# A change to a kernel

A Trainium2 kernel in Tile. Each change is traced through the code before it is run; then its result is given, and at the end why.

## The inputs

From the reference program:

~~~python
D_MODEL = 4096
BATCH = 1
SEQ = 256
DEPTH = 1
MIX_WIDTH = D_MODEL
NSA_WIDTH = D_MODEL // 2
GM_WIDTH = D_MODEL // 4
MEM_WIDTH = D_MODEL // 4
DH = 128
N_HEADS_NSA = NSA_WIDTH // DH
HEADS_PER_GROUP = 4
N_KV = N_HEADS_NSA // HEADS_PER_GROUP
KV_WIDTH = N_KV * DH
N_BRANCH = 3
CMP_LEN = 32
CMP_STRIDE = 16
SLC_BLOCK = 64
SLC_RATIO = SLC_BLOCK // CMP_STRIDE
TOP_N = 16
WINDOW = 512
Q_BLOCK = 128
CHUNK = 128
GM_GROUPS = 4
GM_DG = GM_WIDTH // GM_GROUPS
MEM_LEN = 256
MEM_HEADS = 4
MEM_DH = MEM_WIDTH // MEM_HEADS
LN_EPS = 1e-5
SPLIT_SIZES = (NSA_WIDTH,
               KV_WIDTH, KV_WIDTH,
               KV_WIDTH, KV_WIDTH,
               KV_WIDTH, KV_WIDTH,
               N_HEADS_NSA * N_BRANCH,
               NSA_WIDTH,
               GM_WIDTH, GM_WIDTH, GM_WIDTH,
               MEM_WIDTH, MEM_WIDTH)
IN_WIDTH = 2 * NSA_WIDTH + 6 * KV_WIDTH + N_HEADS_NSA * N_BRANCH + 3 * GM_WIDTH + 2 * MEM_WIDTH
_first_inputs = setup_inputs
~~~

The reference program's inputs, by name, type and shape:

~~~text
x: float32 [1, 256, 4096]
mem: float32 [1, 256, 4096]
w_in: float32 [4096, 12336]
w_cmp_k1: float32 [4096, 128]
w_cmp_k2: float32 [128, 128]
w_cmp_v1: float32 [4096, 128]
w_cmp_v2: float32 [128, 128]
pe_cmp_k: float32 [32, 128]
pe_cmp_v: float32 [32, 128]
gm_ln_g: float32 [1024]
gm_ln_b: float32 [1024]
w_spatial: float32 [4, 128, 128]
b_spatial: float32 [4, 128]
w_mem_kv: float32 [4096, 2048]
w_out: float32 [4096, 4096]
ln_g: float32 [4096]
ln_b: float32 [4096]
~~~

## The kernel

This version passes the check below.

~~~python
import heapq
from contextlib import ExitStack
import concourse.bass as bass
import concourse.tile as tile
from concourse import mybir
from concourse.masks import make_identity
from concourse._compat import with_exitstack
F32 = mybir.dt.float32
F32R = mybir.dt.float32r
AF = mybir.ActivationFunctionType
OP = mybir.AluOpType
AX = mybir.AxisListType
P = 128
D_MODEL = 4096
SEQ = 256
NT = SEQ // P
KT = D_MODEL // P
DH = 128
HEADS = 16
HG = 4
KV = 4
N_CMP = 15
CMP_STRIDE = 16
CMP_LEN = 32
GM_GROUPS = 4
LN_EPS = 1e-5
ZD = 5
W1, W2 = 4, 4
ALPHA = 2.0 ** 0.25
SCALE = DH ** -0.5
MSCALE = 256 ** -0.5
FAR = 1e30
GELU_C = 0.7978845608028654
GELU_A = 0.044715
O_Q, O_KC, O_VC, O_KS, O_VS, O_KW, O_VW, O_GATE = 0, 2048, 2560, 3072, 3584, 4096, 4608, 5120
O_ZN, O_U, O_V, O_ZG, O_QM, O_ZM = 5168, 7216, 8240, 9264, 10288, 11312
def slope(h):
    return 2.0 ** (-8.0 * (h + 1) / HEADS)
def bcast_rows(ap, n):
    return bass.AP(tensor=ap.tensor, offset=ap.offset, ap=[[0, P], [1, n]])
@with_exitstack
def decoder_layer(ctx: ExitStack, tc: tile.TileContext, x, mem, w_in, w_cmp_k1, w_cmp_k2, w_cmp_v1,
                  w_cmp_v2, pe_cmp_k, pe_cmp_v, gm_ln_g, gm_ln_b, w_spatial, b_spatial, w_mem_kv,
                  w_out, ln_g, ln_b, out):
    nc = tc.nc
    x2, mem2, out2 = x[0], mem[0], out[0]
    const = ctx.enter_context(tc.tile_pool(name="const", bufs=1))
    pages = ctx.enter_context(tc.tile_pool(name="pages", bufs=18))
    wp = ctx.enter_context(tc.tile_pool(name="wp", bufs=3))
    work = ctx.enter_context(tc.tile_pool(name="work", bufs=2))
    psum = ctx.enter_context(tc.tile_pool(name="psum", bufs=4, space=bass.MemoryType.PSUM))
    ctx.enter_context(tc.manual_schedule())
    def page(dtype, name):
        return pages.tile([P, 2048], dtype, name=name, tag="pg")
    def side_bank(name):
        return psum.tile([P, 512], F32, name=name, tag="sd", bufs=3)
    queue, seq, now = [], [0], [0]
    def later(fn, delay=1, cost=0.0):
        seq[0] += 1
        heapq.heappush(queue, (now[0] + delay, seq[0], cost, fn))
    def chain(items):
        items = [it if len(it) == 3 else (1,) + it for it in items]
        def go(i):
            items[i][2]()
            if i + 1 < len(items):
                later(lambda: go(i + 1), *items[i + 1][:2])
        later(lambda: go(0), *items[0][:2])
    BUDGET = 1.1
    def run_side():
        spent, kept = 0.0, []
        while queue and queue[0][0] <= now[0]:
            ready, s, cost, fn = heapq.heappop(queue)
            if cost and spent and spent + cost > BUDGET:
                kept.append((ready, s, cost, fn))
                continue
            spent += cost
            fn()
        for k in kept:
            heapq.heappush(queue, k)
    zeros = const.tile([P, 32], F32, name="zeros")
    nc.vector.memset(zeros, 0.0)
    def warm_up(n):
        ps = side_bank("ps_warm")
        for _ in range(n):
            nc.tensor.matmul(ps[:32, :P], zeros, zeros[:, 0:1].to_broadcast([P, P]), start=True, stop=True)
    ident = const.tile([P, P], F32, name="ident")
    make_identity(nc, ident)
    eps = const.tile([P, 1], F32, name="eps")
    nc.gpsimd.memset(eps, LN_EPS)
    dist = const.tile([P, SEQ], F32, name="dist")
    nc.gpsimd.iota(dist, pattern=[[-1, SEQ]], base=P, channel_multiplier=1,
                   allow_small_or_imprecise_dtypes=True)
    nc.gpsimd.affine_select(dist, dist, pattern=[[-1, SEQ]], base=P, channel_multiplier=1,
                            compare_op=OP.is_ge, fill=FAR)
    distc = const.tile([P, NT, N_CMP], F32, name="distc")
    nc.gpsimd.iota(distc, pattern=[[P, NT], [-CMP_STRIDE, N_CMP]], base=1 - CMP_LEN,
                   channel_multiplier=1, allow_small_or_imprecise_dtypes=True)
    nc.gpsimd.affine_select(distc, distc, pattern=[[P, NT], [-CMP_STRIDE, N_CMP]], base=1 - CMP_LEN,
                            channel_multiplier=1, compare_op=OP.is_ge, fill=FAR)
    maskc = const.tile([P, NT, N_CMP], F32, name="maskc")
    nc.gpsimd.memset(maskc, 1.0)
    nc.gpsimd.affine_select(maskc, maskc, pattern=[[P, NT], [-CMP_STRIDE, N_CMP]], base=1 - CMP_LEN,
                            channel_multiplier=1, compare_op=OP.is_ge, fill=0.0)
    alibic = const.tile([P, NT, HEADS, N_CMP], F32, name="alibic")
    def build_alibic():
        for h in range(HEADS):
            nc.vector.tensor_scalar_mul(alibic[:, :, h, :], distc, -slope(h))
    fst = const.tile([P, NT, 8, 6], F32, name="fst")
    lnc = const.tile([P, NT, 35], F32R, name="lnc")
    mv = const.tile([P, NT, 5], F32, name="mv")
    nc.gpsimd.memset(lnc.bitcast(F32), 0.0)
    nc.gpsimd.memset(lnc[:, :, 2:35:32].bitcast(F32), 1.0)
    gates = const.tile([P, NT, HEADS * 3], F32, name="gates")
    kcT = const.tile([P, KV, N_CMP], F32, name="kcT")
    vcn = const.tile([N_CMP, 2, KV * DH], F32R, name="vcn")
    wsT = const.tile([P, GM_GROUPS, P], F32, name="wsT")
    bT = const.tile([P, GM_GROUPS], F32, name="bT")
    fold = const.tile([P, 2, KV * N_CMP], F32, name="fold")
    idv = ident.rearrange("p (s g c) -> p s g c", s=2, g=KV)
    for a in range(2):
        nc.vector.tensor_tensor(fold[:, a].rearrange("p (g j) -> p g j", g=KV), idv[:, 0, :, a:a + N_CMP],
                                idv[:, 1, :, a:a + N_CMP], op=OP.add)
    peT = const.tile([P, 2, CMP_LEN], F32, name="peT")
    w2 = const.tile([P, 2, DH], F32, name="w2")
    def load_small():
        pe = work.tile([P, 2, 512], F32, name="pe", tag="nat")
        ws = work.tile([P, 2, 512], F32, name="ws", tag="nat")
        wsv = ws[:, 0, :].rearrange("p (g s) -> p g s", g=GM_GROUPS)
        for k, (dst, src) in enumerate((
                (w2[:, 0, :], w_cmp_k2), (w2[:, 1, :], w_cmp_v2), (pe[:CMP_LEN, 0, :DH], pe_cmp_k),
                (pe[:CMP_LEN, 1, :DH], pe_cmp_v), (pe[:GM_GROUPS, 0, DH:2 * DH], b_spatial),
                (wsv, w_spatial.rearrange("g t s -> t g s")))):
            later(lambda dst=dst, src=src: nc.sync.dma_start(dst, src), k + 1)
        later(lambda: nc.gpsimd.affine_select(wsv, wsv, pattern=[[0, GM_GROUPS], [-1, P]], base=0,
                                              channel_multiplier=1, compare_op=OP.is_ge, fill=0.0), 8)
        def t1():
            ps = side_bank("ps_small")
            nc.tensor.transpose(ps[:, 0:CMP_LEN], pe[:CMP_LEN, 0, :DH], ident[:CMP_LEN, :CMP_LEN])
            nc.tensor.transpose(ps[:, 32:32 + CMP_LEN], pe[:CMP_LEN, 1, :DH], ident[:CMP_LEN, :CMP_LEN])
            nc.tensor.transpose(ps[:, 64:64 + GM_GROUPS], pe[:GM_GROUPS, 0, DH:2 * DH],
                                ident[:GM_GROUPS, :GM_GROUPS])
            later(lambda: (nc.vector.tensor_copy(peT.rearrange("p a l -> p (a l)"), ps[:, 0:64]),
                           nc.vector.tensor_copy(bT, ps[:, 64:64 + GM_GROUPS])))
        def t2():
            ps = side_bank("ps_ws")
            for g in range(GM_GROUPS):
                nc.tensor.transpose(ps[:, g * P:(g + 1) * P], wsv[:, g, :], ident)
            later(lambda: nc.scalar.activation(wsT.rearrange("p g t -> p (g t)"), ps, AF.Copy))
        later(t1, 9, 0.3)
        later(t2, 11, 0.5)
    def split_from(src, hi, lo):
        nc.scalar.activation(hi, src, AF.Copy)
        nc.vector.tensor_tensor(lo, src, hi.bitcast(F32), op=OP.subtract)
    def product3(out, w, m, start, stop):
        nc.tensor.matmul(out, w[0], m[1], start=start, stop=False)
        nc.tensor.matmul(out, w[1], m[0], start=False, stop=False)
        nc.tensor.matmul(out, w[0], m[0], start=False, stop=stop)
    def load_rows(src, kg, name):
        t = work.tile([P, NT, 512], F32, name=name, tag="nat")
        nc.sync.dma_start(t, src[:, kg * 512:(kg + 1) * 512].rearrange("(t p) d -> p t d", p=P))
        return t
    def transposed_group(nat, pg, name, steps_between, halves=(0, 1)):
        pv = pg.rearrange("p (b s t) -> p b s t", b=4, s=2)
        def half(i):
            ps = side_bank(name)
            for b in range(2):
                for t in range(NT):
                    c = (2 * i + b) * P
                    nc.tensor.transpose(ps[:, b * SEQ + t * P:b * SEQ + (t + 1) * P],
                                        nat[:, t, c:c + P], ident)
            pb = ps.rearrange("p (b t) -> p b t", b=2)
            def evac():
                split_from(pb, pv[:, 2 * i:2 * i + 2, 0, :], pv[:, 2 * i:2 * i + 2, 1, :])
            if steps_between:
                later(evac)
            else:
                evac()
        if steps_between:
            chain([(0.45, lambda: half(0)), (0.45, lambda: half(1))])
        else:
            for i in halves:
                half(i)
    class Chunk:
        def __init__(self, w, col, width, ops, order, done, name, sums=None, scale=1.0):
            self.w, self.col, self.width, self.ops = w, col, width, ops
            self.order, self.done, self.name = order, done, name
            self.sums, self.scale = sums, scale
            self.acc = []
    chunks = []
    memp = [None] * 8
    xp = [None] * 8
    yp = {}
    def x_op(kt, part, t, src):
        return src[kt // 4][:, ((kt % 4) * 2 + part) * SEQ + t * P:((kt % 4) * 2 + part) * SEQ + (t + 1) * P]
    natural = list(range(KT))
    def add(w, col, width, src, done, name, order=natural):
        chunks.append(Chunk(w, col, width, src, order, done, name))
    def add_T(w, col, src, sums, done, name, scale=1.0):
        chunks.append(Chunk(w, col, 512, src, natural, done, name, sums, scale))
    def sum_block(c, b):
        a, dst = c.acc[b], c.sums(b)
        t = work.tile([P, 512], F32, name="rest", tag="y")[:, :SEQ]
        nc.scalar.activation(t, a[:, SEQ:], AF.Copy, scale=c.scale)
        nc.vector.scalar_tensor_tensor(dst, a[:, :SEQ], c.scale, t, op0=OP.mult, op1=OP.add)
    def buffer_T(name):
        t = [None]
        def sums(b):
            if b == 0:
                t[0] = work.tile([P, 4, SEQ], F32, name=name, tag="nat")
            return t[0][:, b]
        return t, sums
    kmT = [None]
    vm = [None]
    def add_km(j):
        t, sums = buffer_T("km")
        def done(c):
            if j == 0:
                kmT[0] = [page(F32R, "kmT").rearrange("p (b t) -> p b t", b=8) for _ in range(2)]
            for i in range(2):
                b = slice(4 * j + 2 * i, 4 * j + 2 * i + 2)
                split_from(t[0][:, 2 * i:2 * i + 2], kmT[0][0][:, b], kmT[0][1][:, b])
        add_T(w_mem_kv, 512 * j, memp, sums, done, f"km{j}")
    def done_vm(j):
        def f(c):
            if j == 0:
                vm[0] = [page(F32R, "vm").rearrange("p (t n) -> p t n", t=NT) for _ in range(2)]
            for i in range(NT):
                n = slice(j * 512, (j + 1) * 512)
                split_from(c.acc[i], vm[0][0][:, i, n], vm[0][1][:, i, n])
        return f
    def add_z(col, dst, name):
        t, sums = buffer_T("z")
        def done(c):
            d = dst()
            def sig(b):
                nc.scalar.activation(d[:, b], t[0][:, b], AF.Sigmoid)
                later(lambda: nc.vector.tensor_tensor(d[:, b], t[0][:, b], d[:, b], op=OP.mult))
            later(lambda: sig(slice(0, 2)), ZD)
            later(lambda: sig(slice(2, 4)), ZD + 1)
        add_T(w_in, col, xp, sums, done, name)
    zmT, qmT = [None] * 2, [None] * 2
    def add_zm(j):
        def dst():
            if j == 0:
                zmT[0] = page(F32, "zmT").rearrange("p (j b t) -> p j b t", j=2, b=4)
            return zmT[0][:, j]
        add_z(O_ZM + 512 * j, dst, f"zm{j}")
    def y_page(first, name):
        pg = page(F32R, name)
        yp[first // 4] = pg
        return pg.rearrange("p (b s t) -> p b s t", b=4, s=2)
    def gated(ps, z, dst, lo_dst, name):
        y = work.tile([P, 512], F32, name=name, tag="y")
        nc.vector.tensor_tensor(y.rearrange("p (b t) -> p b t", b=z.shape[1]), ps, z, op=OP.mult)
        yv = y.rearrange("p (b t) -> p b t", b=z.shape[1])
        later(lambda: split_from(yv, dst, lo_dst))
    def add_qm(j):
        t, sums = buffer_T("qm")
        def done(c):
            qmT[j] = page(F32R, "qmT").rearrange("p (b s t) -> p b s t", b=4, s=2)
            for i in range(2):
                b = slice(2 * i, 2 * i + 2)
                split_from(t[0][:, b], qmT[j][:, b, 0], qmT[j][:, b, 1])
            later(lambda: mem_attention(j), 1)
        add_T(w_in, O_QM + 512 * j, xp, sums, done, f"qm{j}", MSCALE)
    def mem_attention(j):
        yv = y_page(24 + 4 * j, f"y_mem{j}")
        prob, pT, ops = {}, {}, []
        def scores(t):
            ps = side_bank("ps_ms")
            for hh in range(2):
                for b in range(2):
                    blk = 2 * hh + b
                    product3(ps[:, hh * SEQ:(hh + 1) * SEQ],
                             [qmT[j][:, blk, s, t * P:(t + 1) * P] for s in range(2)],
                             [kmT[0][s][:, 4 * j + blk, :] for s in range(2)], b == 0, b == 1)
            def soft():
                nm = work.tile([P, 8], F32, name="nm", tag="st", bufs=6)
                nc.vector.tensor_reduce(nm[:, 0:2], ps.rearrange("p (h m) -> p h m", h=2), axis=AX.X,
                                        op=OP.max, negate=True)
                pr = work.tile([P, 512], F32, name="pm", tag="sm", bufs=5)
                prob[t] = pr
                def exps():
                    for hh in range(2):
                        nc.scalar.activation(pr[:, hh * SEQ:(hh + 1) * SEQ], ps[:, hh * SEQ:(hh + 1) * SEQ], AF.Exp,
                                             bias=nm[:, hh:hh + 1], accum_out=nm[:, 2 + hh:3 + hh])
                def norm():
                    nc.vector.reciprocal(nm[:, 4:6], nm[:, 2:4])
                    for hh in range(2):
                        nc.vector.tensor_scalar_mul(pr[:, hh * SEQ:(hh + 1) * SEQ],
                                                    pr[:, hh * SEQ:(hh + 1) * SEQ], nm[:, 4 + hh:5 + hh])
                later(exps)
                later(norm, 2)
            later(soft)
        def trans(hh):
            ps = side_bank("ps_mt")
            for m in range(2):
                for t in range(NT):
                    nc.tensor.transpose(ps[:, m * SEQ + t * P:m * SEQ + (t + 1) * P],
                                        prob[t][:, hh * SEQ + m * P:hh * SEQ + (m + 1) * P], ident)
            pt = work.tile([P, 2, 512], F32R, name="pTm", tag="pT", bufs=2)
            pT[hh] = pt
            later(lambda: split_from(ps, pt[:, 0], pt[:, 1]))
        def pv(hh):
            ps = side_bank("ps_mo")
            for b in range(2):
                for m in range(2):
                    n = ((2 * j + hh) * 2 + b) * P
                    product3(ps[:, b * SEQ:(b + 1) * SEQ], [vm[0][s][:, m, n:n + P] for s in range(2)],
                             [pT[hh][:, s, m * SEQ:(m + 1) * SEQ] for s in range(2)], m == 0, m == 1)
            later(lambda: gated(ps.rearrange("p (b t) -> p b t", b=2), zmT[0][:, j, 2 * hh:2 * hh + 2, :],
                                yv[:, 2 * hh:2 * hh + 2, 0, :], yv[:, 2 * hh:2 * hh + 2, 1, :], "ym"))
        chain([(1.3, lambda: scores(0)), (1.3, lambda: scores(1)), (4, 0.45, lambda: trans(0)),
               (0.45, lambda: trans(1)), (1.3, lambda: pv(0)), (1.3, lambda: pv(1))])
    def add_cmp(which):
        t, sums = buffer_T("c")
        def done(c):
            blk = []
            def half(a):
                pe = peT[:, which, a * CMP_STRIDE:(a + 1) * CMP_STRIDE]
                u = work.tile([P, 4, SEQ], F32, name="cpe", tag="nat") if a == 0 else t[0]
                blk.append(page(F32R, f"blk{which}").rearrange("p (s n) -> p s n", s=2))
                nc.vector.tensor_tensor(u.rearrange("p g (j l) -> p (g j) l", l=CMP_STRIDE),
                                        t[0].rearrange("p g (j l) -> p (g j) l", l=CMP_STRIDE),
                                        pe[:, None, :].to_broadcast([P, 64, CMP_STRIDE]), op=OP.add)
                uv = u.rearrange("p g t -> p (g t)")
                later(lambda: split_from(uv, blk[a][:, 0], blk[a][:, 1]))
            half(0)
            later(lambda: half(1))
            later(lambda: compress(which, blk), 2)
        add_T(w_in, (O_KC, O_VC)[which], xp, sums, done, ("kc", "vc")[which])
    def compress(which, blk):
        w1d = (w_cmp_k1, w_cmp_v1)[which]
        acc, w1, w1s, osb = [None], {}, {}, [None]
        def load(i):
            w1[i] = page(F32, "w1").rearrange("p (l h) -> p l h", h=P)
            nc.sync.dma_start(w1[i], w1d[i * 2048:(i + 1) * 2048, :].rearrange("(l p) h -> p l h", p=P))
        def parts(i, j):
            if j == 0:
                w1s[i] = page(F32R, "w1s").rearrange("p (l s h) -> p l s h", s=2, h=P)
            l = slice(4 * j, 4 * j + 4)
            k = slice((8 * i + 4 * j) % 16, (8 * i + 4 * j) % 16 + 4)
            split_from(w1[i // 2][:, k], w1s[i][:, l, 0], w1s[i][:, l, 1])
        def mm(i):
            if i == 0:
                acc[0] = side_bank("ps_h")
            for l in range(8 * i, 8 * i + 8):
                a, r = divmod(l, CMP_STRIDE)
                rows = blk[a].rearrange("p s (c l) -> p (s c) l", l=CMP_STRIDE)[:, :, r]
                nc.tensor.matmul(acc[0][:, a * 256:(a + 1) * 256], rows, w1s[i][:, l % 8].rearrange("p s h -> p (s h)"),
                                 start=(r == 0), stop=(r == CMP_STRIDE - 1))
        def out():
            osb[0] = work.tile([P, 512], F32, name="osb", tag="y")
            nc.scalar.activation(osb[0], acc[0], AF.Copy)
        def add():
            acc[0] = side_bank("ps_h2")
            for q in range(4):
                nc.tensor.matmul(acc[0][:, :n], osb[0][:, q * P:(q + 1) * P], fold[:, q // 2], start=(q == 0),
                                 stop=(q == 3))
        n = KV * N_CMP
        t = work.tile([P, 2, n], F32, name="gelu", tag="gelu", bufs=1)
        def gelu():
            nc.scalar.activation(t[:, 0, :], acc[0][:, :n], AF.Copy)
            nc.vector.tensor_tensor(t[:, 1, :], t[:, 0, :], t[:, 0, :], op=OP.mult)
            nc.vector.tensor_tensor(t[:, 1, :], t[:, 1, :], t[:, 0, :], op=OP.mult)
            nc.vector.scalar_tensor_tensor(t[:, 1, :], t[:, 1, :], GELU_A, t[:, 0, :], op0=OP.mult, op1=OP.add)
            nc.scalar.activation(t[:, 1, :], t[:, 1, :], AF.Tanh, scale=GELU_C)
        def gelu2():
            nc.vector.tensor_scalar(t[:, 1, :], t[:, 1, :], 1.0, 0.5, op0=OP.add, op1=OP.mult)
            nc.vector.tensor_tensor(t[:, 1, :], t[:, 1, :], t[:, 0, :], op=OP.mult)
        def second():
            ps = side_bank("ps_c2")
            if which == 0:
                nc.tensor.matmul(ps[:, :n], w2[:, 0, :], t[:, 1, :], start=True, stop=True)
                later(lambda: nc.vector.tensor_copy(kcT.rearrange("p g j -> p (g j)"), ps[:, :n]))
            else:
                for g in range(KV):
                    nc.tensor.matmul(ps[:N_CMP, g * DH:(g + 1) * DH], t[:, 1, g * N_CMP:(g + 1) * N_CMP],
                                     w2[:, 1, :], start=True, stop=True)
                later(lambda: split_from(ps[:N_CMP, :], vcn[:, 0], vcn[:, 1]))
        load(0)
        load(1)
        later(lambda: parts(0, 0), 1)
        later(lambda: parts(0, 1), 2)
        items = [(4, 0, lambda: None)]
        for i in range(4):
            if i < 3:
                items.append((0, 0, lambda i=i: parts(i + 1, 0)))
            items.append((0, 0.9, lambda i=i: mm(i)))
            if i < 3:
                items.append((1, 0, lambda i=i: parts(i + 1, 1)))
                items.append((1, 0, lambda: None))
        chain(items + [(0, out), (0.4, add), (0, gelu), (0, lambda: None), (0, gelu2), (0.4, second)])
    kswT, vsw = [None], [None]
    def add_k(br):
        def sums(b):
            if kswT[0] is None:
                kswT[0] = page(F32, "kswT").rearrange("p (g r t) -> p g r t", g=KV, r=2)
            return kswT[0][:, b, br, :]
        add_T(w_in, (O_KS, O_KW)[br], xp, sums, lambda c: None, ("ks", "kw")[br])
    def done_v(br, lo, hi, src=0):
        def f(c):
            if vsw[0] is None:
                vsw[0] = [page(F32R, "vsw").rearrange("p (r t n) -> p r t n", r=2, t=NT) for _ in range(2)]
            for i in range(NT):
                split_from(c.acc[i][:, src:src + hi - lo], vsw[0][0][:, br, i, lo:hi], vsw[0][1][:, br, i, lo:hi])
        return f
    def done_vg(c):
        done_v(1, 280, 512)(c)
        for i in range(NT):
            nc.vector.tensor_copy(gates[:, i, :], c.acc[i][:, 232:280])
        later(lambda: nc.scalar.activation(gates, gates, AF.Sigmoid), 2)
    zq = {}
    def add_zn(g):
        def dst():
            zq[g] = page(F32, f"zq{g}").rearrange("p (a h t) -> p a h t", a=2, h=HG)
            return zq[g][:, 0]
        add_z(O_ZN + 512 * g, dst, f"zn{g}")
    def add_q(g):
        add_T(w_in, O_Q + 512 * g, xp, lambda b: zq[g][:, 1, b], lambda c: nsa(g), f"q{g}", SCALE)
    def nsa(g):
        yv = y_page(4 * g, f"y_nsa{g}")
        zT, qT = zq[g][:, 0], zq[g][:, 1]
        a, b = (nsa_block(g, t, yv, zT, qT) for t in range(NT))
        items = [a["cmp"], b["cmp"]] + a["scores"] + b["scores"][:3] + a["norm"] + a["out"]
        items += b["scores"][3:] + b["norm"] + b["out"]
        chain(items)
    def nsa_block(g, t, yv, zT, qT):
        nk = (t + 1) * P
        d = dist[:, SEQ - nk:]
        hu = 2 - t
        s = work.tile([P, 64], F32, name="coef", tag="coef", bufs=4)
        pc = work.tile([P, HG, 16], F32, name="pc", tag="pc", bufs=4)
        pcv = pc[:, :, :N_CMP]
        probs, pT, o = {}, {}, [None]
        def cmp_scores():
            ps = side_bank("ps_sc")
            for h in range(HG):
                nc.tensor.matmul(ps[:, h * N_CMP:(h + 1) * N_CMP], qT[:, h, t * P:(t + 1) * P], kcT[:, g, :],
                                 start=True, stop=True)
            def soft():
                nc.vector.tensor_tensor(pcv, ps[:, :HG * N_CMP].rearrange("p (h j) -> p h j", h=HG),
                                        alibic[:, t, 4 * g:4 * g + 4, :], op=OP.add)
                nc.vector.tensor_reduce(s[:, 48:52], pcv, axis=AX.X, op=OP.max, negate=True)
                nc.vector.tensor_tensor(pcv, pcv, s[:, 48:52, None].to_broadcast([P, HG, N_CMP]), op=OP.add)
            def fin():
                nc.vector.tensor_tensor(pcv, pcv, maskc[:, t, None, :].to_broadcast([P, HG, N_CMP]), op=OP.mult)
                nc.vector.tensor_reduce(s[:, 0:12:3], pcv, axis=AX.X, op=OP.add)
            later(soft, 1)
            later(lambda: nc.scalar.activation(pcv, pcv, AF.Exp), 2)
            later(fin, 3)
        def scores(u):
            ps = side_bank("ps_s")
            p = work.tile([P, hu, 2, nk], F32, name="p", tag="sm", bufs=5)
            psv = ps.rearrange("p (h r k) -> p h r k", h=hu, r=2)
            for i in range(hu):
                h = hu * u + i
                probs[h] = p[:, i]
                nc.tensor.matmul(psv[:, i], qT[:, h, t * P:(t + 1) * P], kswT[0][:, g, :, :nk], start=True, stop=True)
            def soft():
                for i in range(hu):
                    nc.vector.scalar_tensor_tensor(p[:, i], d[:, None, :].to_broadcast([P, 2, nk]),
                                                   -slope(4 * g + hu * u + i), psv[:, i], op0=OP.mult, op1=OP.add)
                nc.vector.tensor_reduce(s[:, 24 + 2 * hu * u:24 + 2 * hu * (u + 1)],
                                        p.rearrange("p h r k -> p (h r) k"), axis=AX.X, op=OP.max, negate=True)
            def exps():
                for i in range(hu):
                    h = hu * u + i
                    for r in range(2):
                        nc.scalar.activation(p[:, i, r], p[:, i, r], AF.Exp,
                                             bias=s[:, 24 + 2 * h + r:25 + 2 * h + r],
                                             accum_out=s[:, 3 * h + 1 + r:3 * h + 2 + r])
            later(soft, 1)
            later(exps, 2)
        def coefs():
            nc.vector.tensor_scalar_max(s[:, 0:12], s[:, 0:12], 1e-30)
            nc.vector.reciprocal(s[:, 12:24], s[:, 0:12])
            nc.vector.tensor_tensor(s[:, 12:24], s[:, 12:24], gates[:, t, 12 * g:12 * g + 12], op=OP.mult)
            nc.vector.tensor_tensor(pcv, pcv, s[:, 12:24:3, None].to_broadcast([P, HG, N_CMP]), op=OP.mult)
        def weigh(h):
            for r in range(2):
                nc.vector.tensor_scalar_mul(probs[h][:, r], probs[h][:, r], s[:, 13 + 3 * h + r:14 + 3 * h + r])
        def trans(r, kb):
            ps = side_bank("ps_pt")
            n = P if r < 2 else N_CMP
            for h in range(HG):
                src = probs[h][:, r, kb * P:(kb + 1) * P] if r < 2 else pcv[:, h]
                nc.tensor.transpose(ps[:n, h * P:(h + 1) * P], src, ident)
            pt = work.tile([P, 2, 512], F32R, name="pT", tag="pT", bufs=2)
            pT[r, kb] = pt[:n]
            later(lambda: split_from(ps[:n], pt[:n, 0], pt[:n, 1]))
        terms = [(2, 0)] + [(r, kb) for kb in range(t + 1) for r in range(2)]
        def pv(i):
            r, kb = terms[i]
            if i == 0:
                o[0] = side_bank("ps_o")
            d = slice(g * DH, (g + 1) * DH)
            w = [vcn[:, s, d] if r == 2 else vsw[0][s][:, r, kb, d] for s in range(2)]
            product3(o[0], w, [pT[r, kb][:, s] for s in range(2)], i == 0, i == len(terms) - 1)
            if i == len(terms) - 1:
                later(lambda: gated(o[0].rearrange("p (b t) -> p b t", b=HG), zT[:, :, t * P:(t + 1) * P],
                                    yv[:, :, 0, t * P:(t + 1) * P], yv[:, :, 1, t * P:(t + 1) * P], "yn"))
        out = [(1, 0.45, lambda: trans(*terms[0])), (0, 0.45, lambda: trans(*terms[1]))]
        for i in range(len(terms)):
            out.append((1, 0.65, lambda i=i: pv(i)))
            if i + 2 < len(terms):
                out.append((0, 0.2, lambda i=i: trans(*terms[i + 2])))
        return {"cmp": (0, 0.2, cmp_scores),
                "scores": [(1, 0.86, lambda u=u: scores(u)) for u in range(HG // hu)],
                "norm": [(3, 0, coefs), (1, 0, lambda: (weigh(0), weigh(1))), (1, 0, lambda: (weigh(2), weigh(3)))],
                "out": out}
    vraw, svb, gmst = [None], [None], [None]
    def done_gv(j):
        def f(c):
            if j == 0:
                vraw[0] = page(F32, "vraw").rearrange("p (t n) -> p t n", t=NT)
                gmst[0] = const.tile([P, NT, 2, 6], F32, name="gmst")
            for i in range(NT):
                nc.scalar.activation(vraw[0][:, i, j * 512:(j + 1) * 512], c.acc[i], AF.Copy)
                nc.vector.bn_stats(gmst[0][:, i, j, :], c.acc[i])
            if j == 1:
                gm_norm()
        return f
    def gm_norm():
        gb = [work.tile([P, 2, 512], F32, name=n, tag="nat") for n in ("gmg", "gmb")]
        gv = [t.rearrange("p a n -> p (a n)") for t in gb]
        nc.sync.dma_start(gv[0], bcast_rows(gm_ln_g, 1024))
        nc.sync.dma_start(gv[1], bcast_rows(gm_ln_b, 1024))
        mv = const.tile([P, NT, 4], F32, name="gmmv")
        def stats():
            for i in range(NT):
                nc.vector.bn_aggr(mv[:, i, 0:2], gmst[0][:, i].rearrange("p a s -> p (a s)"))
                nc.scalar.activation(mv[:, i, 2:3], mv[:, i, 1:2], AF.Sqrt, bias=eps)
        def stats2():
            for i in range(NT):
                nc.vector.reciprocal(mv[:, i, 3:4], mv[:, i, 2:3])
        def norm(i):
            v = vraw[0][:, i, :]
            nc.vector.tensor_scalar(v, v, mv[:, i, 0:1], mv[:, i, 3:4], op0=OP.subtract, op1=OP.mult)
        def affine(i, k, op):
            v = vraw[0][:, i, :]
            nc.vector.tensor_tensor(v, v, gv[k], op=op)
        def spatial(i, gp):
            ps = side_bank("ps_sv")
            for g in range(2):
                n = (2 * gp + g) * 256
                nc.tensor.matmul(ps[:, g * 256:(g + 1) * 256], wsT[:, 2 * gp + g, :], vraw[0][:, i, n:n + 256],
                                 start=True, stop=True)
            def evac():
                if svb[0] is None:
                    svb[0] = page(F32, "svb").rearrange("p (t n) -> p t n", t=NT)
                for g in range(2):
                    n = (2 * gp + g) * 256
                    nc.vector.tensor_scalar_add(svb[0][:, i, n:n + 256], ps[:, g * 256:(g + 1) * 256],
                                                bT[:, 2 * gp + g:2 * gp + g + 1])
            later(evac)
        items = [(0, stats), (0, lambda: None), (0, stats2), (0, lambda: norm(0)), (0, lambda: norm(1))]
        items += [(0, lambda i=i, k=k, op=op: affine(i, k, op)) for i in range(NT)
                  for k, op in ((0, OP.mult), (1, OP.add))]
        items += [(0.9, lambda i=i, gp=gp: spatial(i, gp)) for gp in range(2) for i in range(NT)]
        chain(items)
    def done_zg(j):
        def f(c):
            z = work.tile([P, NT, 512], F32, name="zg", tag="nat")
            for i in range(NT):
                nc.scalar.activation(z[:, i, :], c.acc[i], AF.Sigmoid)
            def times():
                for i in range(NT):
                    nc.vector.tensor_tensor(z[:, i, :], c.acc[i], z[:, i, :], op=OP.mult)
            def gate():
                for i in range(NT):
                    n = svb[0][:, i, j * 512:(j + 1) * 512]
                    nc.vector.tensor_tensor(n, n, z[:, i, :], op=OP.mult)
            later(times, 1)
            later(gate, 2)
        return f
    def done_u(j):
        def f(c):
            nat = work.tile([P, NT, 512], F32, name="yg", tag="nat")
            for i in range(NT):
                nc.vector.tensor_tensor(nat[:, i, :], c.acc[i], svb[0][:, i, j * 512:(j + 1) * 512], op=OP.mult)
            yv = y_page(16 + 4 * j, f"y_gm{j}")
            def evac(i, ps):
                split_from(ps.rearrange("p (b t) -> p b t", b=2), yv[:, 2 * i:2 * i + 2, 0, :],
                           yv[:, 2 * i:2 * i + 2, 1, :])
            def half(i):
                ps = side_bank("ps_yg")
                for b in range(2):
                    for t in range(NT):
                        n = (2 * i + b) * P
                        nc.tensor.transpose(ps[:, b * SEQ + t * P:b * SEQ + (t + 1) * P], nat[:, t, n:n + P], ident)
                later(lambda: evac(i, ps))
            chain([(0.45, lambda: half(0)), (0.45, lambda: half(1))])
        return f
    res, gb = [None] * 4, [None] * 2
    xr, gr = {}, {}
    def res_of(i, n):
        return res[2 * i + n // 4][:, (n % 4) * 512:(n % 4 + 1) * 512]
    def before_out(n):
        xr[n] = load_rows(x2, n, "xr")
        gr[n] = work.tile([P, NT, 512], F32, name="gr", tag="nat")[:, 0, :]
        nc.sync.dma_start(gr[n], bcast_rows(ln_g[n * 512:(n + 1) * 512], 512))
    def load_gb(s):
        t = page(F32, "gbraw")
        gb[s] = page(F32R, "gb")
        nc.gpsimd.memset(t[0:35], 0.0)
        for p0 in (0, 32):
            for r, n, v in ((0, 2, ln_g), (2, 1, ln_b)):
                v = v[s * 2048:(s + 1) * 2048]
                nc.sync.dma_start(t[p0 + r:p0 + r + n], bass.AP(tensor=v.tensor, offset=v.offset,
                                                                ap=[[0, n], [1, 2048]]))
        def parts(q):
            c = slice(q * 512, (q + 1) * 512)
            nc.scalar.activation(gb[s][0:35, c], t[0:35, c], AF.Copy)
            nc.vector.tensor_tensor(gb[s][32:35, c], t[32:35, c], gb[s][32:35, c].bitcast(F32), op=OP.subtract)
        for q in range(4):
            later(lambda q=q: parts(q), 4 + 2 * q)
    def residual(n, i, acc):
        if n % 4 == 0:
            res[2 * i + n // 4] = page(F32, f"res{i}_{n}")
        r = res_of(i, n)
        nc.vector.scalar_tensor_tensor(r, xr[n][:, i, :], ALPHA, acc, op0=OP.mult, op1=OP.add)
        nc.vector.bn_stats(fst[:, i, n, :], r)
    def times_g(n, i):
        r = res_of(i, n)
        nc.vector.tensor_tensor(r, r, gr[n], op=OP.mult)
    def done_out(n):
        def f(c):
            residual(n, 0, c.acc[0])
            later(lambda: residual(n, 1, c.acc[1]), 1)
            later(lambda: times_g(n, 0), 2)
            later(lambda: times_g(n, 1), 3)
        return f
    lnr = [None] * NT
    def ln_coefs(i, meanwhile):
        nc.vector.bn_aggr(mv[:, i, 0:2], fst[:, i].rearrange("p a s -> p (a s)"))
        nc.scalar.activation(mv[:, i, 2:3], mv[:, i, 1:2], AF.Sqrt, bias=eps)
        meanwhile()
        nc.vector.reciprocal(mv[:, i, 3:4], mv[:, i, 2:3])
        nc.vector.scalar_tensor_tensor(mv[:, i, 4:5], mv[:, i, 0:1], -1.0, mv[:, i, 3:4], op0=OP.mult, op1=OP.mult)
        nmr = mv[:, i, 4:5].to_broadcast([P, 2])
        nc.vector.tensor_copy(lnc[:, i, 0:33:32], nmr)
        nc.vector.tensor_tensor(lnc[:, i, 1:34:32], nmr, lnc[:, i, 0:33:32].bitcast(F32), op=OP.subtract)
    def ln_rows(i):
        ps = side_bank("ps_lnc")
        nc.tensor.transpose(ps[:35, :P], lnc[:, i, :].bitcast(F32), ident)
        lnr[i] = work.tile([35, P], F32R, name="lnr", tag="lnr", bufs=2)
        nc.scalar.activation(lnr[i], ps[:35, :P], AF.Copy)
    def ln_piece(i, n):
        ps = side_bank("ps_ln")
        c = slice((n % 4) * 512, (n % 4 + 1) * 512)
        nc.tensor.matmul(ps, lnr[i], gb[n // 4][0:35, c], start=True, stop=True)
        def out():
            r = res_of(i, n)
            nc.vector.scalar_tensor_tensor(r, r, mv[:, i, 3:4], ps, op0=OP.mult, op1=OP.add)
            nc.sync.dma_start(out2[i * P:(i + 1) * P, n * 512:(n + 1) * 512], r)
        return out
    for j in range(2):
        add_km(j)
    for j in range(2):
        add(w_mem_kv, 1024 + 512 * j, 512, memp, done_vm(j), f"vm{j}")
    for j in range(2):
        add_zm(j)
    for j in range(2):
        add_qm(j)
    add_cmp(0)
    add_cmp(1)
    add_k(0)
    add(w_in, O_VS, 512, xp, done_v(0, 0, 512), "vs")
    add_k(1)
    add(w_in, O_VW, 280, xp, done_v(1, 0, 280), "vw")
    add(w_in, O_VW + 280, 280, xp, done_vg, "vg")
    for g in range(KV):
        add_zn(g)
        add_q(g)
    for j in range(2):
        add(w_in, O_V + 512 * j, 512, xp, done_gv(j), f"gv{j}")
    for j in range(2):
        add(w_in, O_ZG + 512 * j, 512, xp, done_zg(j), f"zg{j}")
    for j in range(2):
        add(w_in, O_U + 512 * j, 512, xp, done_u(j), f"u{j}")
    y_order = list(range(24, 32)) + list(range(0, 16)) + list(range(16, 24))
    for n in range(8):
        add(w_out, 512 * n, 512, yp, done_out(n), f"out{n}", y_order)
    KG = 2
    LEAD = 6
    NS = KT // KG
    steps = [(c, k) for c in chunks for k in range(0, KT, KG)]
    nsteps = len(steps)
    tail = nsteps - NS
    raw, parts = {}, {}
    def load(i, pieces=1):
        if i >= nsteps:
            return
        c, k = steps[i]
        t = wp.tile([P, KG, 512], F32, name="w", tag="w", bufs=4)
        r0 = c.order[k] * P
        src = c.w[r0:r0 + KG * P, c.col:c.col + c.width].rearrange("(k p) n -> p k n", p=P)
        for q in range(pieces):
            ks = slice(q * KG // pieces, (q + 1) * KG // pieces)
            nc.sync.dma_start(t[:, ks, :c.width], src[:, ks])
        raw[i] = t
    def split(i, j):
        if i >= nsteps:
            return
        c = steps[i][0]
        kind = "wppywpps"[(i - tail) % 8] if i >= tail else "w"
        if kind == "p":
            if j == 0:
                parts[i] = page(F32R, "wt").rearrange("p (j s n) -> p j s n", j=KG, s=2)
            hi, lo = parts[i][:, j, 0], parts[i][:, j, 1]
        elif kind == "y":
            t = work.tile([P, 2, 512], F32R, name="wt", tag="pT", bufs=2)
            hi, lo = t[:, 0], t[:, 1]
        elif kind == "s":
            hi, lo = (work.tile([P, 512], F32R, name="wt", tag="sm", bufs=5) for _ in range(2))
        else:
            hi = wp.tile([P, 512], F32R, name="wh", tag="wh", bufs=4)
            lo = wp.tile([P, 512], F32R, name="wl", tag="wl", bufs=4)
        split_from(raw[i][:, j, :c.width], hi[:, :c.width], lo[:, :c.width])
        parts[i, j] = hi, lo
    def new_acc(c):
        c.acc.append(psum.tile([P, 512], F32, name="acc", tag="acc", bufs=5))
    def products_T(i, half):
        c, k = steps[i]
        for b in (2 * half, 2 * half + 1):
            if k == 0:
                new_acc(c)
            for j in range(KG):
                kt = c.order[k + j]
                x = c.ops[kt // 4][:, (kt % 4) * 512:(kt % 4 + 1) * 512]
                hi, lo = (w[:, b * P:(b + 1) * P] for w in parts[i, j])
                if k + j < KT - 1:
                    nc.tensor.matmul(c.acc[b], hi, x, start=(k + j == 0), stop=False)
                nc.tensor.matmul(c.acc[b][:, :SEQ], lo, x[:, :SEQ], start=False, stop=False)
                if k + j == KT - 1:
                    nc.tensor.matmul(c.acc[b], hi, x, start=False, stop=True)
            if k == KT - KG:
                if b:
                    sum_block(c, b - 1)
                if b == 3:
                    later(lambda: sum_block(c, 3), 0)
    def products(i, j, tiles=range(NT)):
        c, k = steps[i]
        if c.sums:
            return products_T(i, j)
        hi, lo = parts[i, j]
        kt = c.order[k + j]
        first, last = k + j == 0, k + j == KT - 1
        for t in tiles:
            a = c.acc[t][:, :c.width]
            xh, xl = x_op(kt, 0, t, c.ops), x_op(kt, 1, t, c.ops)
            product3(a, (xh, xl), (hi[:, :c.width], lo[:, :c.width]), first, last)
    mnat = {}
    mnat[0] = work.tile([P, NT, 512], F32, name="mn", tag="nat")
    rows0 = mem2[:, 0:512].rearrange("(t p) d -> p t d", p=P)
    nc.sync.dma_start(mnat[0][:, :, 0:256], rows0[:, :, 0:256])
    load(0, 2)
    nc.sync.dma_start(mnat[0][:, :, 256:512], rows0[:, :, 256:512])
    load(1)
    mnat[1] = load_rows(mem2, 1, "mn")
    load(2)
    warm_up(W1)
    memp[0] = page(F32R, "mem0")
    transposed_group(mnat[0], memp[0], "ps_m", False, (0,))
    warm_up(W2)
    split(0, 0)
    split(0, 1)
    for i in range(tail):
        now[0] = i
        c, k = steps[i]
        if k == 0 and not c.sums:
            for _ in range(NT):
                new_acc(c)
        load(i + 3)
        if i < 16 and i % 2 == 0 and i // 2 + 2 < 8:
            mnat[i // 2 + 2] = load_rows(mem2, i // 2 + 2, "mn")
        if c.name.startswith("out") and k == 12:
            before_out(int(c.name[3:]))
        if c.name in ("out2", "out3") and k == 8:
            load_gb(int(c.name[3:]) - 2)
        split(i + 1, 0)
        if c.sums:
            split(i + 1, 1)
        products(i, 0)
        if not c.sums:
            split(i + 1, 1)
        products(i, 1)
        if i < 16 and i % 2 == 0 and i // 2 + 1 < 8:
            g = i // 2 + 1
            if g == 1:
                transposed_group(mnat[0], memp[0], "ps_m", False, (1,))
            memp[g] = page(F32R, f"mem{g}")
            transposed_group(mnat[g], memp[g], "ps_m", False)
        if i == 17:
            build_alibic()
            load_small()
        if c.name == "vm1" and k % 4 == 0:
            g = k // 4
            xp[g] = page(F32R, f"x{g}")
            nat = load_rows(x2, g, "xn")
            later(lambda nat=nat, g=g: transposed_group(nat, xp[g], "ps_x", True), 1)
        if k == KT - KG:
            later(lambda c=c: c.done(c), LEAD + 1 if c.name == "out6" else 1)
        run_side()
    c = chunks[-1]
    for _ in range(NT):
        new_acc(c)
    for k in range(NS + LEAD):
        i = tail + k
        now[0] = i
        load(i + 3)
        if k == LEAD + 5:
            before_out(7)
            nc.scalar.activation(mv[:, 0, 2:3], eps, AF.Sqrt)
        split(i + 1, 0)
        if k == NS + 2:
            ln_rows(0)
        if k < NS:
            products(i, 0, (0,))
        if k >= LEAD:
            products(i - LEAD, 0, (1,))
        split(i + 1, 1)
        if k < NS:
            products(i, 1, (0,))
        if k >= NS + 2:
            ln_piece(0, 2 * (k - NS - 2))()
        if k >= LEAD:
            products(i - LEAD, 1, (1,))
        if k == NS - 1:
            residual(7, 0, c.acc[0])
            ln_coefs(0, lambda: times_g(7, 0))
        if k >= NS + 2 and k < NS + LEAD - 1:
            ln_piece(0, 2 * (k - NS) - 3)()
        run_side()
    assert not queue, len(queue)
    ends = [ln_piece(0, n) for n in range(2 * LEAD - 5, 8)]
    residual(7, 1, c.acc[1])
    ln_coefs(1, lambda: times_g(7, 1))
    for f in ends:
        f()
    ln_rows(1)
    for n in range(8):
        ln_piece(1, n)()
_INS = ["x", "mem", "w_in", "w_cmp_k1", "w_cmp_k2", "w_cmp_v1", "w_cmp_v2", "pe_cmp_k", "pe_cmp_v",
        "gm_ln_g", "gm_ln_b", "w_spatial", "b_spatial", "w_mem_kv", "w_out", "ln_g", "ln_b"]
_OUTS = [((1, SEQ, D_MODEL), "float32")]
def kernel(**inputs):
    import numpy as _np
    import concourse.bacc as _bacc
    import concourse.tile as _tile
    from concourse import mybir as _mybir
    from concourse.bass_utils import run_bass_kernel_spmd as _run
    nc = _bacc.Bacc("TRN2", target_bir_lowering=False, num_devices=1, dynamic_dma_scratch_size=1024)
    arrays, args = {}, []
    for name in _INS:
        a = _np.ascontiguousarray(inputs[name])
        arrays[f"in_{name}_dram"] = a
        args.append(nc.dram_tensor(f"in_{name}_dram", a.shape, _mybir.dt.from_np(a.dtype), kind="ExternalInput").ap())
    for i, (shape, dtype) in enumerate(_OUTS):
        dt = _mybir.dt.from_np(_np.dtype(dtype))
        args.append(nc.dram_tensor(f"out_{i}_dram", shape, dt, kind="ExternalOutput").ap())
    with _tile.TileContext(nc) as tc:
        decoder_layer(tc, *args)
    r = _run(nc, [arrays], core_ids=[0])
    return r.results[0]["out_0_dram"]
~~~

## The check

Each version is built for the chip and then run in the instruction-level simulator with its race detector on. The run must end, and the outputs must be finite and agree with the reference within bounds. A version can fail by a data race, a semaphore race, a deadlock, NaN or inf, wrong values, a read of memory that it has not written, or a refusal by the build. The simulator fills memory that was never written with NaN and refuses most reads of bytes that still belong to an earlier tile. Tile gives a tile its slot at its first write; tiles of one tag take their slots in the order in which the code first writes them, while other ready work may be reordered; a deadlock over slots is found when the kernel is built.

## Change 1, to the kernel above

~~~diff
--- before.py
+++ after.py
@@ -45,7 +45,7 @@
     nc = tc.nc
     x2, mem2, out2 = x[0], mem[0], out[0]
     const = ctx.enter_context(tc.tile_pool(name="const", bufs=1))
-    pages = ctx.enter_context(tc.tile_pool(name="pages", bufs=18))
+    pages = ctx.enter_context(tc.tile_pool(name="pages", bufs=17))
     wp = ctx.enter_context(tc.tile_pool(name="wp", bufs=3))
     work = ctx.enter_context(tc.tile_pool(name="work", bufs=2))
     psum = ctx.enter_context(tc.tile_pool(name="psum", bufs=4, space=bass.MemoryType.PSUM))
@@ -111,7 +111,7 @@
     nc.gpsimd.memset(lnc.bitcast(F32), 0.0)
     nc.gpsimd.memset(lnc[:, :, 2:35:32].bitcast(F32), 1.0)
     gates = const.tile([P, NT, HEADS * 3], F32, name="gates")
-    kcT = const.tile([P, KV, N_CMP], F32, name="kcT")
+    keys = const.tile([P, KV, 16 + 2 * SEQ], F32, name="keys")
     vcn = const.tile([N_CMP, 2, KV * DH], F32R, name="vcn")
     wsT = const.tile([P, GM_GROUPS, P], F32, name="wsT")
     bT = const.tile([P, GM_GROUPS], F32, name="bT")
@@ -372,7 +372,7 @@
             ps = side_bank("ps_c2")
             if which == 0:
                 nc.tensor.matmul(ps[:, :n], w2[:, 0, :], t[:, 1, :], start=True, stop=True)
-                later(lambda: nc.vector.tensor_copy(kcT.rearrange("p g j -> p (g j)"), ps[:, :n]))
+                later(lambda: nc.vector.tensor_copy(keys[:, :, 1:16], ps[:, :n].rearrange("p (g j) -> p g j", g=KV)))
             else:
                 for g in range(KV):
                     nc.tensor.matmul(ps[:N_CMP, g * DH:(g + 1) * DH], t[:, 1, g * N_CMP:(g + 1) * N_CMP],
@@ -391,12 +391,10 @@
                 items.append((1, 0, lambda i=i: parts(i + 1, 1)))
                 items.append((1, 0, lambda: None))
         chain(items + [(0, out), (0.4, add), (0, gelu), (0, lambda: None), (0, gelu2), (0.4, second)])
-    kswT, vsw = [None], [None]
+    vsw = [None]
     def add_k(br):
         def sums(b):
-            if kswT[0] is None:
-                kswT[0] = page(F32, "kswT").rearrange("p (g r t) -> p g r t", g=KV, r=2)
-            return kswT[0][:, b, br, :]
+            return keys[:, b, 16 + br * SEQ:16 + (br + 1) * SEQ]
         add_T(w_in, (O_KS, O_KW)[br], xp, sums, lambda c: None, ("ks", "kw")[br])
     def done_v(br, lo, hi, src=0):
         def f(c):
@@ -422,7 +420,7 @@
         yv = y_page(4 * g, f"y_nsa{g}")
         zT, qT = zq[g][:, 0], zq[g][:, 1]
         a, b = (nsa_block(g, t, yv, zT, qT) for t in range(NT))
-        items = [a["cmp"], b["cmp"]] + a["scores"] + b["scores"][:3] + a["norm"] + a["out"]
+        items = a["scores"] + b["scores"][:3] + a["norm"] + a["out"]
         items += b["scores"][3:] + b["norm"] + b["out"]
         chain(items)
     def nsa_block(g, t, yv, zT, qT):
@@ -433,36 +431,43 @@
         pc = work.tile([P, HG, 16], F32, name="pc", tag="pc", bufs=4)
         pcv = pc[:, :, :N_CMP]
         probs, pT, o = {}, {}, [None]
-        def cmp_scores():
-            ps = side_bank("ps_sc")
-            for h in range(HG):
-                nc.tensor.matmul(ps[:, h * N_CMP:(h + 1) * N_CMP], qT[:, h, t * P:(t + 1) * P], kcT[:, g, :],
-                                 start=True, stop=True)
-            def soft():
-                nc.vector.tensor_tensor(pcv, ps[:, :HG * N_CMP].rearrange("p (h j) -> p h j", h=HG),
-                                        alibic[:, t, 4 * g:4 * g + 4, :], op=OP.add)
-                nc.vector.tensor_reduce(s[:, 48:52], pcv, axis=AX.X, op=OP.max, negate=True)
-                nc.vector.tensor_tensor(pcv, pcv, s[:, 48:52, None].to_broadcast([P, HG, N_CMP]), op=OP.add)
+        def cmp_soft():
+            nc.vector.tensor_reduce(s[:, 48:52], pcv, axis=AX.X, op=OP.max, negate=True)
+            nc.vector.tensor_tensor(pcv, pcv, s[:, 48:52, None].to_broadcast([P, HG, N_CMP]), op=OP.add)
             def fin():
                 nc.vector.tensor_tensor(pcv, pcv, maskc[:, t, None, :].to_broadcast([P, HG, N_CMP]), op=OP.mult)
                 nc.vector.tensor_reduce(s[:, 0:12:3], pcv, axis=AX.X, op=OP.add)
-            later(soft, 1)
-            later(lambda: nc.scalar.activation(pcv, pcv, AF.Exp), 2)
-            later(fin, 3)
+            later(lambda: nc.scalar.activation(pcv, pcv, AF.Exp), 1)
+            later(fin, 2)
         def scores(u):
-            ps = side_bank("ps_s")
             p = work.tile([P, hu, 2, nk], F32, name="p", tag="sm", bufs=5)
-            psv = ps.rearrange("p (h r k) -> p h r k", h=hu, r=2)
+            k0 = N_CMP + nk
+            banks = []
             for i in range(hu):
                 h = hu * u + i
                 probs[h] = p[:, i]
-                nc.tensor.matmul(psv[:, i], qT[:, h, t * P:(t + 1) * P], kswT[0][:, g, :, :nk], start=True, stop=True)
+                ps = side_bank("ps_s")
+                pw = ps[:, k0:k0 + nk] if t == 0 else side_bank("ps_w")[:, :nk]
+                q = qT[:, h, t * P:(t + 1) * P]
+                nc.tensor.matmul(ps[:, :k0], q, keys[:, g, 1:16 + nk], start=True, stop=True)
+                nc.tensor.matmul(pw, q, keys[:, g, 16 + SEQ:16 + SEQ + nk], start=True, stop=True)
+                banks.append((ps, pw))
             def soft():
                 for i in range(hu):
-                    nc.vector.scalar_tensor_tensor(p[:, i], d[:, None, :].to_broadcast([P, 2, nk]),
-                                                   -slope(4 * g + hu * u + i), psv[:, i], op0=OP.mult, op1=OP.add)
+                    h = hu * u + i
+                    ps, pw = banks[i]
+                    nc.vector.tensor_tensor(pcv[:, h], ps[:, :N_CMP], alibic[:, t, 4 * g + h, :], op=OP.add)
+                    if t == 0:
+                        nc.vector.scalar_tensor_tensor(p[:, i], d[:, None, :].to_broadcast([P, 2, nk]), -slope(4 * g + h),
+                                                       ps[:, N_CMP:k0 + nk].rearrange("p (r k) -> p r k", r=2),
+                                                       op0=OP.mult, op1=OP.add)
+                    else:
+                        for r, sc in enumerate((ps[:, N_CMP:k0], pw)):
+                            nc.vector.scalar_tensor_tensor(p[:, i, r], d, -slope(4 * g + h), sc, op0=OP.mult, op1=OP.add)
                 nc.vector.tensor_reduce(s[:, 24 + 2 * hu * u:24 + 2 * hu * (u + 1)],
                                         p.rearrange("p h r k -> p (h r) k"), axis=AX.X, op=OP.max, negate=True)
+                if u == HG // hu - 1:
+                    cmp_soft()
             def exps():
                 for i in range(hu):
                     h = hu * u + i
@@ -505,8 +510,7 @@
             out.append((1, 0.65, lambda i=i: pv(i)))
             if i + 2 < len(terms):
                 out.append((0, 0.2, lambda i=i: trans(*terms[i + 2])))
-        return {"cmp": (0, 0.2, cmp_scores),
-                "scores": [(1, 0.86, lambda u=u: scores(u)) for u in range(HG // hu)],
+        return {"scores": [(1, 0.9, lambda u=u: scores(u)) for u in range(HG // hu)],
                 "norm": [(3, 0, coefs), (1, 0, lambda: (weigh(0), weigh(1))), (1, 0, lambda: (weigh(2), weigh(3)))],
                 "out": out}
     vraw, svb, gmst = [None], [None], [None]
@@ -683,7 +687,7 @@
     for n in range(8):
         add(w_out, 512 * n, 512, yp, done_out(n), f"out{n}", y_order)
     KG = 2
-    LEAD = 6
+    LEAD = 5
     NS = KT // KG
     steps = [(c, k) for c in chunks for k in range(0, KT, KG)]
     nsteps = len(steps)
@@ -704,7 +708,7 @@
         if i >= nsteps:
             return
         c = steps[i][0]
-        kind = "wppywpps"[(i - tail) % 8] if i >= tail else "w"
+        kind = "wppywps"[(i - tail) % 7] if i >= tail else "w"
         if kind == "p":
             if j == 0:
                 parts[i] = page(F32R, "wt").rearrange("p (j s n) -> p j s n", j=KG, s=2)
~~~

### Trace

1. Diff in order.
 - `pages` drops from 18 to 17 slots of 8192 bytes.
 - `kcT` becomes `keys`, [128, 4, 528] F32.
 - The compress copy now goes to `keys[:, :, 1:16]`.
 - The `kswT` page is gone; `sums` returns `keys[:, b, 16+br*256 : ...]`.
 - `nsa` drops the two "cmp" items.
 - `cmp_scores` becomes `cmp_soft`, called from the last `soft`.
 - `scores` takes up to two "sd" banks per head and uses combined matmuls.
 - The scores cost becomes 0.9.
 - `LEAD` becomes 5 and the kind string becomes "wppywps" with period 7.

2. Space, in bytes per partition.
 - Pages: 17*8192 = 139264.
 - `wp`: 16384 + 8192 + 8192 = 32768.
 - `work`: nat 8192, y 4096, st 192, sm 10240, pT 8192, gelu 480, coef 1024, pc 1024, lnr 1024, in all 34464.
 - `const`, with small tiles rounded up to 32: 128+512+32+1024+128+128+1920+384+288+64+384+8448+4096+2048+32+480+256+1024+96+32 = 21504.
 - The total is 228000. 224 KiB is 229376; less 1024 of scratch that is 228352. Against the passing code the change is -8192 + 8448 - 256 = 0. It fits.

3. Writers of `keys`. Columns 1..15 come from `tensor_copy(keys[:, :, 1:16], ...)`, with matching shapes [128,4,15]. Columns 16..271 come from ks and 272..527 from kw. Column 0 is never written; do reads touch it? `keys[:, g, 1:16 + nk]` starts at 1, so no. The kc, ks and kw chunks all precede q0; the compress chain starts after kc and has the vc, ks, vs, kw, vw, vg, zn0 and q0 chunks, 16 steps each, to finish in. Closed.

4. Matmul shapes and banks.
 - For t=0, nk=128 and k0=143. The outputs are `ps[:, 0:143]` and `ps[:, 143:271]` of one bank, disjoint, each with start and stop. The second start clears the bank's bits but not its data, as the Trainium skill's PSUM page states, and nothing accumulates there afterwards.
 - For t=1, k0=271 fits one bank, and the window part of 256 goes to another. N stays below 512.
 - The vector operations read one PSUM input each, with `d` or `alibic` from SBUF. The view `ps[:, 15:271]` as (2, 128) matches the slc and win halves. Legal.

5. Could "sd", with 3 slots, deadlock? `scores(0)` for t=0 takes 2 banks, as does each t=1 call. `later(soft, 1)` is pushed inside `items[i][2]()`, before `later(lambda: go(i + 1), ...)`, so at the next step `soft(u)` is emitted before `scores(u+1)`. Its readers are therefore written ahead of the bank that needs the slot. Before `b["scores"][3:]` the last `pv` pushes `gated` ahead of the next chain item, so `o` is read first. No cycle appears.

6. "sm", with 5 slots: a's 2 tiles and b's first 3 fill it. The sixth is written in b's `soft(3)`, after all of a's `trans` have read a's tiles. Closed.

7. Statistics for block a. Does `fin` precede `coefs`? With a's `scores(1)` at step T, `soft` runs at T+1 and calls `cmp_soft`, so Exp runs at T+2 and `fin` at T+3. b's three scores run no earlier than T+1, T+2 and T+3, and `coefs` comes 3 steps after the last, at T+6 at the earliest. `fin` is first. Closed for a.

8. The same question for block b, whose last score item is `b["scores"][3:]`, followed directly by `b["norm"]` with `(3, 0, coefs)`.
 - At step T, `scores(3)` runs and pushes `soft` (T+1, seq n) and `exps` (T+2, seq n+1). Then `go` pushes `coefs` with ready T+3, seq n+2.
 - At T+1, `soft` runs with u == 3, so `cmp_soft` runs. It pushes Exp `later(..., 1)` at T+2 and `later(fin, 2)` at T+3, both with seq above n+2.
 - At T+3 the heap orders by (ready, seq), so `coefs` (T+3, n+2) pops before `fin` (T+3, larger).

9. Can the budget reverse that? `coefs` has cost 0, and `if cost and spent ...` never holds back a zero-cost entry. `soft` and Exp also have cost 0, so they run on time. If `scores(3)` itself is held back, T moves for all of them together. The order is fixed at the build.

10. What does `coefs` then read? `nc.vector.tensor_scalar_max(s[:, 0:12], s[:, 0:12], 1e-30)` reads all 12 columns. `exps` filled columns 3h+1 and 3h+2. Columns 0, 3, 6 and 9 have one writer, `tensor_reduce(s[:, 0:12:3], ...)` in `fin`, now emitted afterwards. In the passing code `cmp_scores` ran at the chain's head, long before. For b of g=0 the "coef" slot is the second of four, first used here, so those bytes were never written and hold the NaN fill. Tile derives its dependencies from code order, so it takes `fin`'s write as one that follows the read and cannot restore the intended order.

11. Effect beyond the read. If the max drops the NaN, the reciprocal gives 1e30 and `pcv` is scaled by about that before the mask; if it keeps it, NaN spreads through `pcv` into `pv`. `fin` then overwrites the four columns too late. The output cannot be right either way. A later group reaching a reused slot would meet an earlier tile's bytes.

12. The remaining places: `LEAD` = 5.
 - At k=18, 19, 20 the even pieces are 0, 2, 4; at k=18, 19 the odd ones are 1, 3. `ends` is range(5, 8), so all 8 are covered once.
 - `ln_rows(0)` at k=18 precedes them, and `before_out(7)` falls at k=10.
 - The second tile's `products` index by `i - LEAD` consistently. Whether each tail slot outlives a lag of 5 was not traced for every kind; the earlier fault comes first.

13. Weighing. The combined matmuls, banks and space hold. The certain fault is in block b of group 0, where `coefs` is emitted before `fin` and reads four never-written columns of `s`. The forecast is an unwritten read at that `tensor_scalar_max`; the rival label is NaN from the same bytes.

Verdict before the run: it reads memory that it has not written, or goes out of bounds (chance of passing: 4 in 100).

### Result

The version deadlocked.

~~~text
DeadlockException: Deadlock detected!
Tile y_nsa3_11100 (needed by I-11588, InstActivation from kernel.py::152) is waiting for a slot of tag 'pg' of pool 'pages' (bufs=17); all of that tag's slots are held by vraw_11582, vsw_5830, vsw_5831, x0_1563, x1_1616, x2_1675, x3_1736, x4_1797, x5_1858, x6_1919, x7_1980, y_mem0_3408, y_mem1_3939, y_nsa0_7857, y_nsa1_8940, y_nsa2_10023, zq3_10584.
Tile w_11649 (needed by I-11650, InstDMACopy from kernel.py::705) is waiting for a slot of tag 'w' (without tag= or offset=, a tile's tag is its name) of pool 'wp' (bufs=4); all of that tag's slots are held by w_11529, w_11560, w_11596, w_11621.
If the tiles on a line above must be live at the same time, raise bufs= for their tag or give some of them another tag.
  line 867, in kernel: with _tile.TileContext(nc) as tc:
~~~

## Trying a fix

The message lists 17 holders: eight x pages, two `vsw`, two `y_mem`, `y_nsa0` to `y_nsa2`, `zq3` and `vraw`. `y_nsa3` needs an eighteenth. With `nsa(3)` at step S, its first `split_from` into `y_nsa3` falls at S+16, behind `done_gv(0)`, which writes `vraw`. Before the change `kswT` gave back a slot after its last read at S+15; dropping that page together with `bufs=17` left none. `vsw` and `zq3` go only after block b, whose ACT work follows. The waiting `w` line is likely a consequence. A repair must write `vraw` after block b's last `pv` (S+26) and `gated` (S+27): `gv0`'s done moves to S+28, keeping 17 pages. Step 8's separate slip is mended too: `fin` moves one step forward.

~~~diff
--- before.py
+++ after.py
@@ -439,5 +439,5 @@
                 nc.vector.tensor_reduce(s[:, 0:12:3], pcv, axis=AX.X, op=OP.add)
             later(lambda: nc.scalar.activation(pcv, pcv, AF.Exp), 1)
-            later(fin, 2)
+            later(fin, 1)
         def scores(u):
             p = work.tile([P, hu, 2, nk], F32, name="p", tag="sm", bufs=5)
@@ -806,5 +806,5 @@
             later(lambda nat=nat, g=g: transposed_group(nat, xp[g], "ps_x", True), 1)
         if k == KT - KG:
-            later(lambda c=c: c.done(c), LEAD + 1 if c.name == "out6" else 1)
+            later(lambda c=c: c.done(c), {"out6": LEAD + 1, "gv0": 13}.get(c.name, 1))
         run_side()
     c = chunks[-1]
~~~

`y_nsa3` takes the seventeenth slot and `vraw` follows block b's release of `vsw` and `zq3`. The accumulators of `gv0` and `gv1` hold four of five banks until S+28, before `zg0` needs two at S+32. `fin` follows Exp in one step, ahead of `coefs`. The tail needs eight y, four res, two gb and three wt pages, exactly 17. The main risk is a fault in the tail, which no run has reached. Chance of passing: 85 in 100.

The patched version passed the check.

The run confirms both edits together; neither hunk ran alone, so no run shows that the `fin` edit is needed, and nothing ran on a chip. The patch cures the deadlock and keeps 17 pages. It gives up the early evacuation of `gv0`, whose banks stay held 12 steps longer. "must" is too strong: the last `pv` alone frees `vsw`. An eighteenth slot, as the message suggests, does not fit the code as it stands: by step 2's sum a few hundred bytes at most are left, and a page takes 8192. The literal 13 follows the chain's length.

## Why change 1 failed

The deciding rule comes from the check's statement: a tile takes its slot at its first write, in code order within a tag. A wait is then hopeless when every read that would release a slot depends on work that the wait holds up. Before the change, one page had its last read ahead of that point, so 18 slots sufficed. The second rule: zero-cost entries of equal ready step run in the order pushed, and a read emitted before its only writer gets no dependency on it.

On a chip. The build stops while the instructions are being ordered, so no program exists and nothing reaches a chip.

The trace in hindsight. Step 2 treated `bufs=17` as a byte sum only ("It fits"), and step 13 went wrong by resting "banks and space hold" on it. Neither listed which pages are live when `vraw` and `y_nsa3` are first written. `page(F32, "vraw")` in `done_gv`, the late split in `gated`, and `b["scores"][3:]` as the last read of `kswT` showed it. Steps 5 and 6 checked the slots of "sd" and "sm" alone; no step counted the live tiles of tag "pg". The byte total itself, 228000, recounts correctly.

Steps 8 to 10 found a second fault that holds on the page. It was not run, because the build stopped first. The patched version does not have it: `fin` is queued for the same step as Exp, behind it and one step before `coefs`. Step 13 ranked this first as certain, but a slot deadlock at the build comes ahead of any simulated read.

To carry over. When a change lowers the `bufs` of a shared tag, list the live tiles at each first write, in code order, and ask whether the reads that free one of them depend on work behind that write. Removing a tile that expired early, along with its slot, can leave nothing for the tile that relied on its release.
